# A change to a kernel

A Trainium2 kernel in Tile for eight cores. Each change is traced through the code before it is run; then its result is given, and at the end why.

## The inputs

From the reference program:

~~~python
D_MODEL = 1024
BATCH = 1
SEQ = 512
DEPTH = 1
DEC_BATCH = 1
DEC_SEQ = 256
PAST_LEN = 128
GRID_W = 64
EPS = 1e-6
POOL_WIDTH = D_MODEL // 2
POOL_WINDOWS = (2, 4, 8, 16)
POOL_GROUPS = len(POOL_WINDOWS)
POOL_GROUP_DIM = POOL_WIDTH // POOL_GROUPS
HEAD_DIM = 64
N_Q_HEADS = 8
N_KV_HEADS = 2
GQA_GROUP = N_Q_HEADS // N_KV_HEADS
ATTN_WIDTH = N_Q_HEADS * HEAD_DIM
KV_WIDTH = N_KV_HEADS * HEAD_DIM
MIX_WIDTH = POOL_WIDTH + ATTN_WIDTH
IN_WIDTH = POOL_WIDTH + ATTN_WIDTH + 2 * KV_WIDTH
ROPE_HALF = HEAD_DIM // 2
ROPE_THETA = 10000.0
ATTN_SCALE = 1.0 / math.sqrt(HEAD_DIM)
Q_BLOCK = 128
PEER_HEADS = 8
PEER_NKEYS = 128
PEER_EXPERTS = PEER_NKEYS * PEER_NKEYS
PEER_KEY_DIM = 256
PEER_HALF = PEER_KEY_DIM // 2
PEER_TOPK = 16
PEER_CHUNK = 128
kernel_name = "hymba_pool_gqa_peer_encoder"
_drawn_inputs = setup_float32
def setup_float32(seed: int = 0) -> dict:
    key = jax.random.key(0)
    ks = jax.random.split(key, 15)
    f32 = jnp.float32
    nrm = lambda k, shape, s: jax.random.normal(k, shape, f32) * s
    return {
        "x_prompt": nrm(ks[0], (BATCH, SEQ, D_MODEL), 1.0),
        "x_sample": nrm(ks[1], (DEC_BATCH, DEC_SEQ, D_MODEL), 1.0),
        "norm1_g": 1.0 + nrm(ks[2], (DEPTH, D_MODEL), 0.02),
        "w_in": nrm(ks[3], (DEPTH, D_MODEL, IN_WIDTH), D_MODEL ** -0.5),
        "pool_w": nrm(ks[4], (DEPTH, POOL_GROUPS, POOL_GROUP_DIM, POOL_GROUP_DIM), POOL_GROUP_DIM ** -0.5),
        "pool_scale": 1.0 + nrm(ks[5], (DEPTH, POOL_WIDTH), 0.02),
        "q_norm_g": 1.0 + nrm(ks[6], (DEPTH, HEAD_DIM), 0.02),
        "k_norm_g": 1.0 + nrm(ks[7], (DEPTH, HEAD_DIM), 0.02),
        "w_out": nrm(ks[8], (DEPTH, MIX_WIDTH, D_MODEL), MIX_WIDTH ** -0.5),
        "norm2_g": 1.0 + nrm(ks[9], (DEPTH, D_MODEL), 0.02),
        "peer_wq": nrm(ks[10], (DEPTH, D_MODEL, PEER_HEADS * PEER_KEY_DIM), D_MODEL ** -0.5),
        "peer_subkeys": nrm(ks[11], (DEPTH, PEER_HEADS, 2, PEER_NKEYS, PEER_HALF), PEER_HALF ** -0.5),
        "peer_u": nrm(ks[12], (DEPTH, PEER_EXPERTS, D_MODEL), D_MODEL ** -0.5),
        "peer_v": nrm(ks[13], (DEPTH, PEER_EXPERTS, D_MODEL), PEER_HEADS ** -0.5),
    }
def setup_float32(seed=0):
    import zlib
    import numpy as np
    out = dict(_drawn_inputs(seed))
    spreads = {}
    factors = {'norm1_g': 2.779, 'pool_scale': 8.216, 'q_norm_g': 8.0, 'k_norm_g': 8.0, 'norm2_g': 21.362}
    for name, (base, spread) in spreads.items():
        noise = np.random.default_rng([zlib.crc32(name.encode()), seed]).standard_normal(out[name].shape)
        drawn = base * np.exp(spread * noise) if base else spread * noise
        out[name] = __import__('jax').numpy.asarray(drawn.astype(out[name].dtype))
    for name, factor in factors.items():
        out[name] = (out[name] * factor).astype(out[name].dtype)
    return out
def setup_inputs():
    return {k: jnp.asarray(v).astype(jnp.bfloat16) for k, v in setup_float32(0).items()}
~~~

## The kernel

This version passes the check below. Parts that the changes do not touch are left out, as marked.

~~~python
import numpy as np
from concourse import mybir, bass
F32 = mybir.dt.float32
F16 = mybir.dt.float16
BF16 = mybir.dt.bfloat16
I32 = mybir.dt.int32
ALU = mybir.AluOpType
ACTF = mybir.ActivationFunctionType
AX = mybir.AxisListType
GROUPS = [list(range(8))]
NC = 8
PP, SS = 64, 32
T = PP + SS
EPS = 1e-6
WINDOWS = (2, 4, 8, 16)
STAIR = ((0, 1, 16), (1, 2, 8), (2, 4, 5), (4, 8, 3), (8, 16, 1))
NCAND = sum((a1 - a0) * n for a0, a1, n in STAIR)
def input_shard_spec():
    chip = ("core_a", "core_b", "hbm")
    return {
        "peer_wq": (None, None, chip),
        "peer_subkeys": (None, chip, None, None, None),
        "peer_u": (None, chip, None),
        "peer_v": (None, chip, None),
    }
def rope_tables():
    inv = 1.0 / (10000.0 ** (np.arange(0, 32, 2, dtype=np.float32) / 32))
    tab = np.zeros((NC, T, 128), np.float32)
    for c in range(NC):
        pos = np.concatenate([PP * c + np.arange(PP), SS * c + np.arange(SS)])
        row, col = (pos // 64).astype(np.float32), (pos % 64).astype(np.float32)
        ar, ac = row[:, None] * inv, col[:, None] * inv
        cos = np.concatenate([np.cos(ar), np.cos(ar), np.cos(ac), np.cos(ac)], 1)
        sin = np.concatenate([-np.sin(ar), np.sin(ar), -np.sin(ac), np.sin(ac)], 1)
        tab[c] = np.concatenate([cos, sin], 1)
    return tab
def band_tables():
    tab = np.zeros((NC, 128, 4, T), np.float32)
    for c in range(NC):
        for n, own, base_row, halo_row, col0 in ((512, PP, 0, T, 0), (256, SS, PP, T + 16, PP)):
            start = own * c
            where = {start + i: base_row + i for i in range(own)}
            for i in range(8):
                if start - 8 + i >= 0:
                    where[start - 8 + i] = halo_row + i
                if start + own + i < n:
                    where[start + own + i] = halo_row + 8 + i
            for g, w in enumerate(WINDOWS):
                for i in range(own):
                    t = start + i
                    lo, hi = max(t - w // 2, 0), min(t + w - w // 2, n)
                    for s in range(lo, hi):
                        tab[c, where[s], g, col0 + i] += 1.0 / (hi - lo)
                    tab[c, base_row + i, g, col0 + i] -= 1.0
    return tab.astype(np.float16)
def const_table():
    tab = np.zeros((NC, 128, 192 + 128), np.float32)
    tab[:, :, 0:192] = band_tables().reshape(NC, 128, 4 * T).view(np.float32)
    tab[:, 0:T, 192:320] = rope_tables()
    return tab
def bc(ap, shape, axis):
    return ap.unsqueeze(axis).to_broadcast(shape)
def kernel(tc, ins, outs):
    nc = tc.nc
    v, s, g, pe, sp = nc.vector, nc.scalar, nc.gpsimd, nc.tensor, nc.sync
    const_d = nc.inline_tensor(const_table(), name="const_tab")
    id16_d = nc.inline_tensor(np.eye(128, dtype=np.float16), name="id16_tab")
    xp, xs_in = ins["x_prompt"], ins["x_sample"]
    w_in, w_out, wq = ins["w_in"], ins["w_out"], ins["peer_wq"]
    pool_w, sk, u, vv = ins["pool_w"], ins["peer_subkeys"], ins["peer_u"], ins["peer_v"]
    from contextlib import ExitStack
    with ExitStack() as es:
        cp = es.enter_context(tc.sbuf_pool(name="const", bufs=1))
        big = es.enter_context(tc.sbuf_pool(name="big", bufs=1))
        pa = es.enter_context(tc.psum_pool(name="psA", bufs=2))
        pb = es.enter_context(tc.psum_pool(name="psB", bufs=4))
        kvP_all = big.tile([128, 2, NC, PP], F16, name="kvP_all")
        kvS_all = big.tile([128, 2, NC, SS], F16, name="kvS_all")
        xnP_all = big.tile([128, NC, 8, PP], F16, name="xnP_all")
        xnS_all = big.tile([128, NC, 8, SS], F16, name="xnS_all")
        sel = big.tile([128, 3, T], F16, name="sel")
        G_all = [big.tile([128, NC, 256], F16, name=f"G_all{j}") for j in range(6)]
        rcv = [big.tile([128, NC, 128], F16, name=f"rcv{j}") for j in range(6)]
# ... lines 84 to 89 left out
        sems = iter(cc.sems)
        def send(dst_ap, src_ap, **pat):
            sem = next(sems)
            n = cc.remote_dma_broadcast_einops(dst_ap, src_ap, remote_sem=sem, **pat)
            return lambda: cc.wait_inc(sem, n, acquire=[dst_ap])
        id16t = cp.tile([128, 128], F16, name="id16t")
        s.dma_start(out=id16t[:], in_=id16_d[:])
        id16 = id16t[:]
        grow = cp.tile([20, 128], BF16, name="grow")
        for i, (nm, n) in enumerate((("norm1_g", 8), ("norm2_g", 8), ("pool_scale", 4))):
            s.dma_start(out=grow[8 * i:8 * i + n, :], in_=ins[nm][0, :].rearrange("(k p) -> k p", p=128))
        s.preload_act_table_set("natural_log_exp_and_others")
        x = cp.tile([128, 1024], BF16, name="x")
        pid = sp.partition_id()
        sp.dma_start(out=x[0:PP, :], in_=xp[0, bass.ds(pid * PP, PP), :])
        sp.dma_start(out=x[PP:T, :], in_=xs_in[0, bass.ds(pid * SS, SS), :])
        wA = big.tile([128, 8, 1280], BF16, name="wA", tag="wA")
        wi_r = w_in[0].rearrange("(k p) n -> p k n", p=128)
        sp.dma_start(out=wA[:, :, 1024:1280], in_=wi_r[:, :, 1024:1280])
        for i in range(4):
            sp.dma_start(out=wA[:, 2 * i:2 * i + 2, 512:1024], in_=wi_r[:, 2 * i:2 * i + 2, 512:1024])
        qkg = cp.tile([T, 2, 64], BF16, name="qkg")
        g.dma_start(out=qkg[:, 1, :], in_=ins["k_norm_g"][0, :].partition_broadcast(T))
        g.dma_start(out=qkg[:, 0, :], in_=ins["q_norm_g"][0, :].partition_broadcast(T))
        pid = g.partition_id()
        ctab = cp.tile([128, 320], F32, name="ctab")
        g.dma_start(out=ctab[:], in_=const_d[bass.ds(pid, 1), :, :].rearrange("o p f -> (o p) f"))
        band = ctab[:, 0:192].bitcast(F16).rearrange("p (w f) -> p w f", w=4)
        rope = ctab[0:T, 192:320]
        left, right = (pid + 7) % 8, (pid + 1) % 8
        xh = cp.tile([32, 1024], BF16, name="xh")
        g.dma_start(out=xh[0:8, :], in_=xp[0, bass.ds(left * PP + PP - 8, 8), :])
        g.dma_start(out=xh[8:16, :], in_=xp[0, bass.ds(right * PP, 8), :])
        g.dma_start(out=xh[16:24, :], in_=xs_in[0, bass.ds(left * SS + SS - 8, 8), :])
        g.dma_start(out=xh[24:32, :], in_=xs_in[0, bass.ds(right * SS, 8), :])
        pw = cp.tile([128, 4, 128], BF16, name="pw")
        g.dma_start(out=pw[:], in_=pool_w[0].rearrange("g i o -> i g o"))
        u_r = u[0].rearrange("(a p) d -> p a d", p=128)
        uR = []
# ... lines 129 to 131 left out
        uR += [rcv[j][:].rearrange("p r f -> p (r f)").bitcast(BF16) for j in range(4)]
        def load_u(eng, i):
            if i < 6:
                f = G_all[i][:].rearrange("p r f -> p (r f)").bitcast(BF16).rearrange("p (a d) -> p a d", a=2)
                eng.dma_start(out=f, in_=u_r[:, 2 * i:2 * i + 2, :])
            else:
                for a in (2 * i, 2 * i + 1):
                    eng.dma_start(out=uR[a], in_=u_r[:, a, :])
        load_u(sp, 0)
        wB = big.tile([128, 8, 1024], BF16, name="wB", tag="wB")
        wo_r = w_out[0].rearrange("(k p) n -> p k n", p=128)
        wqt = big.tile([128, 8, 256], BF16, name="wqt")
        skR = big.tile([128, 2, 128], BF16, name="skR")
        eps = cp.tile([128, 1], F32, name="eps")
        v.memset(eps[:], EPS)
        ln64 = cp.tile([128, 1], F32, name="ln64")
        v.memset(ln64[:], -4.1588830833596715)
        ones = cp.tile([128, 128], BF16, name="ones")
        v.memset(ones[:], 1.0)
        idb = cp.tile([128, 128], BF16, name="idb")
        idf = cp.tile([128, 128], F32, name="idf")
        iota8 = cp.tile([128, 128, 8], F16, name="iota8")
        iotai = cp.tile([128, 4, 128], I32, name="iotai")
        uT = [big.tile([128, 8, 128], BF16, name=f"uT{a}") for a in range(16)]
        skT = big.tile([128, 2, 128], BF16, name="skT")
        half = [0]
        def fill(eng, n=1):
            for _ in range(n):
                a, h = divmod(half[0], 2)
                if a == 16:
                    return
                pt = pb.tile([128, 4, 128], BF16, name="ptu", tag="b")
                for k in range(4):
                    pe.transpose(pt[:, k, :], uR[a][:, (4 * h + k) * 128:(4 * h + k + 1) * 128], idb[:])
                (s.copy if eng is s else v.tensor_copy)(uT[a][:, 4 * h:4 * h + 4], pt[:])
                half[0] += 1
        x1s = cp.tile([128, T, 8], F32, name="x1s")
        xnTP = cp.tile([128, 8, PP], F16, name="xnTP")
        xnTS = cp.tile([128, 8, SS], F16, name="xnTS")
        kvT = [cp.tile([128, 2, n], F16, name=f"kvT{n}") for n in (PP, SS)]
        with tc.sbuf_pool(name="mixer", bufs=1) as mp:
            pg = pb.tile([128, 20], BF16, name="pg", tag="b")
            v.tensor_copy(idb[:], id16)
            pe.transpose(pg[:], grow[:], idb[0:20, 0:20])
            gT = cp.tile([128, 20], F32, name="gT")
            v.tensor_copy(gT[:], pg[:])
            g1, g2, psc = gT[:, 0:8], gT[:, 8:16], gT[:, 16:20]
            hT = []
            for i in (0, 1):
                xT = pb.tile([128, 4, T], F32, name="xT", tag="b")
                for k in range(4):
                    pe.matmul(xT[:, k, :], x[0:T, (4 * i + k) * 128:(4 * i + k + 1) * 128], id16[0:T, 0:T], start=True, stop=True)
                h = mp.tile([128, 4, T], F16, name=f"hT{i}")
                v.tensor_tensor(h[:], xT[:], bc(g1[:, 4 * i:4 * i + 4], [128, 4, T], 2), ALU.mult)
                hT.append(h)
            junk = mp.tile([128, 1024], BF16, name="junk")
            ss1 = mp.tile([T, 1], F32, name="ss1")
            s.activation(junk[0:T, :], x[0:T, :], ACTF.Square, accum_out=ss1[:])
            L1 = mp.tile([T, 1], F32, name="L1")
            s.activation(L1[:], ss1[:], ACTF.Ln, scale=1.0 / 1024, bias=eps[0:T, :])
            rsq = mp.tile([T, 1], F32, name="rsq")
            s.activation(rsq[:], L1[:], ACTF.Exp, scale=-1.0, bias=ln64[0:T, :])
            rs1 = mp.tile([T, 1], F32, name="rs1")
            s.activation(rs1[:], L1[:], ACTF.Exp, scale=-0.5)
            lrs = mp.tile([T, 1], F32, name="lrs")
            v.tensor_scalar(lrs[:], L1[:], -0.5, None, ALU.mult)
            tabs = [mp.tile([T, 2, 64], F32, name=f"tabs{i}") for i in (0, 1)]
            def make_tabs(i, sc):
                v.scalar_tensor_tensor(tabs[i][:, 0, :], rope[:, 0:64], sc, qkg[:, i, :], ALU.mult, ALU.mult)
                for b in (0, 1):
                    f = lambda ap, bb: ap.rearrange("p (c b f) -> p c b f", c=2, b=2)[:, :, bb, :]
                    v.scalar_tensor_tensor(f(tabs[i][:, 1, :], b), f(rope[:, 64:128], b), sc, f(qkg[:, i, :], 1 - b),
                                           ALU.mult, ALU.mult)
            make_tabs(1, 1.0)
            make_tabs(0, 0.125)
            zK = pb.tile([T, 256], F32, name="zK", tag="b")
            for k in range(8):
                pe.matmul(zK[:], hT[k // 4][:, k % 4, :], wA[:, k, 1024:1280], start=k == 0, stop=k == 7)
            def rope_parts(z, nh, ti, nm):
                t1 = mp.tile([T, nh, 64], F32, name="t1" + nm)
                t2 = mp.tile([T, nh, 64], F32, name="t2" + nm)
                for b in (0, 1):
                    f = lambda ap, bb: ap.rearrange("p (h c b f) -> p h c b f", c=2, b=2, f=16)[:, :, :, bb, :]
                    sn = f(tabs[ti][:, 1, :], b).to_broadcast([T, nh, 2, 16])
                    v.tensor_tensor(f(t2[:].rearrange("p h d -> p (h d)"), b), f(z, 1 - b), sn, ALU.mult)
                v.tensor_tensor(t1[:], z.rearrange("p (h d) -> p h d", d=64),
                                bc(tabs[ti][:, 0, :], [T, nh, 64], 1), ALU.mult)
                v.tensor_tensor(t1[:], t1[:], t2[:], ALU.add)
                return t1
            def head_scale(ss, nh, nm):
                rr = mp.tile([T, nh], F32, name="rr" + nm)
                s.activation(rr[:], ss, ACTF.Ln, scale=rsq[:], bias=eps[0:T, :])
                s.activation(rr[:], rr[:], ACTF.Exp, scale=-0.5, bias=lrs[:])
                return rr
            kv16 = mp.tile([T, 2, 128], F16, name="kv16")
            ssk = mp.tile([T, 2], F32, name="ssk")
# ... lines 228 to 231 left out
            tk = rope_parts(zK[:, 0:128], 2, 1, "k")
            v.tensor_tensor(kv16[:, 0, :].rearrange("p (h d) -> p h d", h=2), tk[:], bc(rrk[:], [T, 2, 64], 2), ALU.mult)
            zQ = pb.tile([T, 512], F32, name="zQ", tag="b")
            ptk = pb.tile([128, 2, T], F16, name="ptk", tag="b")
            for k in range(8):
                if k == 4:
                    for i in (0, 1):
                        pe.transpose(ptk[:, i, :], kv16[:, i, :], id16[0:T, 0:T])
                pe.matmul(zQ[:], hT[k // 4][:, k % 4, :], wA[:, k, 512:1024], start=k == 0, stop=k == 7)
            v.tensor_copy(kvT[0][:], ptk[:, :, 0:PP])
            s.copy(kvT[1][:], ptk[:, :, PP:T])
            wait_kv = [send(dst[:], kt[:], repeat="R p c t -> S p c R t") for dst, kt in zip((kvP_all, kvS_all), kvT)]
            g.dma_start(out=wA[:, :, 0:512], in_=wi_r[:, :, 0:512])
            for i in range(2):
                g.dma_start(out=wB[:, 4 * i:4 * i + 4, :], in_=wo_r[:, 4 * i:4 * i + 4, :])
            g.dma_start(out=wqt[:], in_=wq[0].rearrange("(k p) n -> p k n", p=128))
            load_u(g, 1)
            load_u(g, 2)
            g.iota(iotai[:], pattern=[[0, 4], [1, 128]], base=0, channel_multiplier=0)
            sqq = mp.tile([T, 8, 64], F32, name="sqq")
            s.activation(sqq[:], zQ[:].rearrange("p (h d) -> p h d", d=64), ACTF.Square)
            tq = rope_parts(zQ[:], 8, 0, "q")
            ssq = mp.tile([T, 8], F32, name="ssq")
            v.tensor_reduce(ssq[:], sqq[:], AX.X, ALU.add)
            rrq = head_scale(ssq[:], 8, "q")
            xhT = pb.tile([128, 8, 32], F32, name="xhT", tag="b")
            for k in range(8):
                pe.matmul(xhT[:, k, :], xh[:, k * 128:(k + 1) * 128], id16[0:32, 0:32], start=True, stop=True)
            ssh = mp.tile([128, 1], F32, name="ssh")
            s.activation(junk[T:128, :], xh[:], ACTF.Square, accum_out=ssh[T:128, :])
            rsh = mp.tile([128, 1], F32, name="rsh")
            s.activation(rsh[T:128, :], ssh[T:128, :], ACTF.Ln, scale=1.0 / 1024, bias=eps[T:128, :])
            s.activation(rsh[T:128, :], rsh[T:128, :], ACTF.Exp, scale=-0.5)
            q16 = mp.tile([T, 4, 2, 64], F16, name="q16")
            v.tensor_tensor(q16[:].rearrange("p j k d -> p k j d"), tq[:].rearrange("p (k j) d -> p k j d", k=2),
                            bc(rrq[:].rearrange("p (k j) -> p k j", k=2), [T, 2, 4, 64], 3), ALU.mult)
            fill(s, 2)
            ptq = pb.tile([128, 4, T], F16, name="ptq", tag="b")
            for j in range(4):
                pe.transpose(ptq[:, j, :], q16[:, j].rearrange("p k d -> p (k d)"), id16[0:T, 0:T])
            qTp = mp.tile([128, 4, PP], F16, name="qTp")
            qTs = mp.tile([128, 4, SS], F16, name="qTs")
            v.tensor_copy(qTp[:], ptq[:, :, 0:PP])
            s.copy(qTs[:], ptq[:, :, PP:T])
            hH = mp.tile([128, 8, 32], F16, name="hH")
            v.tensor_tensor(hH[:], xhT[:], bc(g1, [128, 8, 32], 2), ALU.mult)
            for w in wait_kv:
                w()
            S = []
            for kv in (0, 1):
                r = slice(kv * 64, kv * 64 + 64)
                for j in (0, 1):
                    ps = pa.tile([128, 512], F32, name="sp2", tag=f"a{j}")
                    pe.matmul(ps[:], qTp[r, 2 * j:2 * j + 2, :].rearrange("p h t -> p (h t)"),
                              kvP_all[r, 0].rearrange("p r t -> p (r t)"), start=True, stop=True)
                    S.append(ps[:])
            ptv = pb.tile([128, 6, 128], F16, name="ptv", tag="b")
# ... lines 289 to 292 left out
            for kv in (0, 1):
                r = slice(kv * 64, kv * 64 + 64)
                ps = pa.tile([128, 256], F32, name="sp3", tag=f"a{kv}")
# ... lines 296 to 298 left out
            V2 = mp.tile([128, 6, 2, 2, 64], F16, name="V2")
            ptv_r = ptv[:].rearrange("p b (k d) -> p b k d", k=2)
            nblk = [4, 4, 4, 4, 2, 2]
            p = [mp.tile([128, 128 * n], F16, name=f"p{i}") for i, n in enumerate(nblk)]
            PT = [mp.tile([128, n, 128], F16, name=f"PT{i}") for i, n in enumerate(nblk)]
            nm = [mp.tile([128, 1], F32, name=f"nm{i}") for i in range(6)]
            l = [mp.tile([128, 1], F32, name=f"l{i}") for i in range(6)]
            dg = [mp.tile([128, 128], F16, name=f"dg{i}") for i in range(6)]
            def smax(i):
                v.tensor_reduce(nm[i][:], S[i], AX.X, ALU.max, negate=True)
                s.activation(p[i][:], S[i], ACTF.Exp, bias=nm[i][:], accum_out=l[i][:])
            def diag(i):
                v.reciprocal(l[i][:], l[i][:])
                v.tensor_scalar(dg[i][:], id16, l[i][:], None, ALU.mult)
            def transp(i, eng):
                ps = pb.tile([128, nblk[i], 128], F32, name="ptp", tag="b")
                for b in range(nblk[i]):
                    pe.matmul(ps[:, b, :], p[i][:, b * 128:(b + 1) * 128], dg[i][:], start=True, stop=True)
                (s.copy if eng is s else v.tensor_copy)(PT[i][:], ps[:])
            smax(0)
            smax(1)
            diag(0)
            transp(0, s)
            smax(2)
            diag(1)
            transp(1, v)
            v.tensor_copy(V2[:, :, :, 1, :], ptv_r)
            s.copy(V2[:, :, :, 0, :], ptv_r)
            smax(3)
            diag(2)
            transp(2, s)
            zP = pb.tile([128, 512], F32, name="zP", tag="b")
            for k in range(8):
                pe.matmul(zP[0:T, :], hT[k // 4][:, k % 4, :], wA[:, k, 0:512], start=k == 0, stop=k == 7)
            for k in range(8):
                pe.matmul(zP[T:128, :], hH[:, k, :], wA[:, k, 0:512], start=k == 0, stop=k == 7)
            smax(4)
            diag(3)
            transp(3, v)
            zp16 = mp.tile([128, 512], F16, name="zp16")
            s.activation(zp16[0:T, :], zP[0:T, :], ACTF.Copy, scale=rs1[:])
            v.tensor_scalar(zp16[T:128, :], zP[T:128, :], rsh[T:128, :], None, ALU.mult)
            smax(5)
            diag(4)
            transp(4, s)
            dps = pb.tile([128, 4, T], F32, name="dps", tag="b")
            for w in range(4):
                pe.matmul(dps[:, w, :], zp16[:, w * 128:(w + 1) * 128], band[:, w, :], start=True, stop=True)
            diag(5)
            transp(5, v)
            dT = mp.tile([128, 4, T], F16, name="dT")
            s.copy(dT[:], dps[:])
            ops = pa.tile([128, 4, 2, 64], F32, name="ops", tag="a0")
            for i in range(4):
# ... lines 353 to 355 left out
            yps = pb.tile([128, 4, T], F32, name="yps", tag="b")
            for w in range(4):
                pe.matmul(yps[:, w, :], pw[:, w, :], dT[:, w, :], start=True, stop=True)
            ops2 = pa.tile([128, 2, 2, 2, 32], F32, name="ops2", tag="a1")
# ... lines 360 to 363 left out
            mixP = mp.tile([128, 4, T], F16, name="mixP")
            v.tensor_tensor(mixP[:], yps[:], bc(psc, [128, 4, T], 2), ALU.mult)
            mixA = mp.tile([128, 4, T], F16, name="mixA")
            for h in (0, 1):
                r = slice(h * 64, h * 64 + 64)
                (s.copy if h else v.tensor_copy)(mixA[r, :, 0:PP], ops[r, :, h, :])
# ... lines 370 to 373 left out
            x1T = [pa.tile([128, 4, 128], F32, name=f"x1T{i}", tag=f"a{i}") for i in (0, 1)]
            for db in range(8):
                pe.matmul(x1T[db // 4][:, db % 4, 0:T], x[0:T, db * 128:(db + 1) * 128], id16[0:T, 0:T], start=db % 4 == 0, stop=False)
            for db in range(8):
                for k in range(4):
                    pe.matmul(x1T[db // 4][:, db % 4, 0:T], wB[:, k, db * 128:(db + 1) * 128], mixP[:, k, :], start=False, stop=False)
            sqx = [mp.tile([128, 4, T], BF16, name=f"sqx{i}") for i in (0, 1)]
            xg = [mp.tile([128, 4, T], F32, name=f"xg{i}") for i in (0, 1)]
            ss2 = pb.tile([128, T], F32, name="ss2", tag="b")
# ... lines 383 to 391 left out
            rs2 = mp.tile([128, T], F32, name="rs2")
# ... lines 393 to 403 left out
        g.dma_start(out=skR[:], in_=sk[0, 0].rearrange("p k e -> k p e"))
        for i in range(3, 8):
            load_u(g, i)
        v_r = vv[0].rearrange("(a p) d -> p a d", p=128)
        vA = big.tile([128, 10, 1024], BF16, name="vA", tag="wA")
        for i in range(2):
            g.dma_start(out=vA[:, 5 * i:5 * i + 5, :], in_=v_r[:, 5 * i:5 * i + 5, :])
        vB = big.tile([128, 6, 1024], BF16, name="vB", tag="wB")
        g.dma_start(out=vB[:], in_=v_r[:, 10:16, :])
        g.iota(iota8[:], pattern=[[1, 128], [0, 8]], base=0, channel_multiplier=0, allow_small_or_imprecise_dtypes=True)
        def vblk(a):
            return vA[:, a, :] if a < 10 else vB[:, a - 10, :]
        while half[0] < 12:
            fill(s if half[0] % 2 else v)
        pts = pb.tile([128, 2, 128], BF16, name="skp", tag="b")
# ... lines 419 to 423 left out
        hidg = rp.tile([128, 16, 768], F16, name="hidg")
        wait_S()
        qT2 = rp.tile([128, 2, 768], F16, name="qT2")
        for hf in (0, 1):
            ps = pb.tile([128, 256], F32, name="qps", tag="b")
# ... lines 429 to 432 left out
        for hf in (0, 1):
            ps = pb.tile([128, 512], F32, name="qps", tag="b")
# ... lines 435 to 437 left out
        sE = rp.tile([128, 6, 2, 128], I32, name="sE")
        sv = rp.tile([128, 6, 2, 16], F32, name="sv")
        for i in range(3):
            ps = pb.tile([128, 2, 2, 128], F32, name="sps", tag="b")
# ... lines 442 to 449 left out
            tmp = [rp.tile([128, 128], F32, name="tmp", tag="tmp", bufs=4) for _ in rows]
# ... lines 451 to 456 left out
        def route():
            svi = sv[:].bitcast(I32)
            c1 = rp.tile([128, 6, 16], I32, name="c1")
            c2 = rp.tile([128, 6, 16], I32, name="c2")
            v.tensor_scalar(c1[:], svi[:, :, 0, :], 127, 7, ALU.bitwise_and, ALU.logical_shift_left)
            v.tensor_scalar(c2[:], svi[:, :, 1, :], 127, None, ALU.bitwise_and)
            mx = rp.tile([128, 6, 1], F32, name="mx")
            v.tensor_scalar(mx[:], sv[:, :, 0, 0:1], 1.0 / 64, None, ALU.add)
            d1 = rp.tile([128, 6, 16], F32, name="d1")
            d2 = rp.tile([128, 6, 16], F32, name="d2")
            v.tensor_tensor(d1[:], sv[:, :, 0, :], mx[:].to_broadcast([128, 6, 16]), ALU.subtract)
            v.tensor_tensor(d2[:], sv[:, :, 1, :], sv[:, :, 1, 0:1].to_broadcast([128, 6, 16]), ALU.subtract)
            cand = rp.tile([128, 6, NCAND], F32, name="cand")
            code = rp.tile([128, 6, NCAND], I32, name="code")
# ... lines 471 to 482 left out
            cv = rp.tile([128, 6, 16], F32, name="cv")
            rest = rp.tile([128, 6, NCAND], F32, name="rest")
# ... lines 485 to 491 left out
            cw = rp.tile([128, 6, 16], F32, name="cw")
            v.tensor_scalar(cw[:].bitcast(I32), cvi, -16384, 8192, ALU.bitwise_and, ALU.bitwise_or)
            s.activation(cw[:], cw[:], ACTF.Exp)
            ii = rp.tile([128, 2, 6, 16], I32, name="ii")
            v.tensor_scalar(ii[:, 0], cvi, 7, 127, ALU.logical_shift_right, ALU.bitwise_and)
            v.tensor_scalar(ii[:, 1], cvi, 127, None, ALU.bitwise_and)
            sel_t = rp.tile([128, 6, 3, 16], F16, name="sel_t")
            v.tensor_copy(sel_t[:, :, 0:2, :].rearrange("p h i k -> p i h k"), ii[:])
            zs = rp.tile([128, 6, 1], F32, name="zs")
# ... lines 501 to 503 left out
            pts = pb.tile([48, 6, 128], F16, name="pts", tag="b")
            for i in range(6):
                pe.transpose(pts[:, i, :], sel_t[:, i].rearrange("p i k -> p (i k)"), id16)
            selT = rp.tile([48, NC, T], F16, name="selT")
# ... lines 508 to 511 left out
        x1g = cp.tile([128, 6, 128], F32, name="x1g")
        waits = [None] * 6
        def gate_batches():
            for j in range(6):
                gs = big.tile([128, 128, 16], F16, name="gs", tag="uraw", bufs=3)
                for hf in (0, 1):
                    t0 = 16 * j + 8 * hf
                    oo = (rp, big)[hf].tile([128, 2, 128, 8], F16, name="oo", tag=("sE", "wqt")[hf])
# ... lines 520 to 524 left out
                    for q in (0, 1):
                        ps = pb.tile([128, 4, 128], F32, name="gps", tag="b")
# ... lines 527 to 534 left out
        for a in range(16):
            ps = pa.tile([128, 512], F32, name="hps", tag="a0")
# ... lines 537 to 544 left out
            ps = pa.tile([128, 256], F32, name="hps", tag="a1")
# ... lines 546 to 556 left out
            if a == 6:
                for jj in (0, 1):
                    ps = pb.tile([128, 3, 128], F32, name="xgp", tag="b")
# ... lines 560 to 562 left out
        def product(j):
            waits[j]()
            at = big.tile([128, 16, NC, 16], F16, name="at", tag="uraw", bufs=3)
            o = 16 * j if j < 4 else 16 * (j - 4)
            hv = hidg[:, :, 0:512] if j < 4 else hidg[:, :, 512:768]
            hv = hv.rearrange("p a (r t) -> p a r t", r=NC)[:, :, :, o:o + 16]
            gv = G_all[j][:].rearrange("p r (a t) -> p a r t", a=16)
            v.tensor_tensor(at[:], hv, gv, ALU.mult)
            return at
        def finish(j):
            rwaits[j]()
            sm = gp.tile([128, 128], F32, name="sm", tag="sm")
            v.tensor_reduce(sm[:], rcv[j][:].rearrange("p r c -> p c r"), AX.X, ALU.add)
            fin = gp.tile([128, 128], BF16, name="fin", tag="fin")
            v.tensor_tensor(fin[:], sm[:], x1g[:, j, :], ALU.add)
            return send(fin_all[j], fin[:], repeat="R p c -> S p R c")
        def store(j, w):
            w()
            o = outs[0][0] if j < 4 else outs[1][0]
            m = 16 * j if j < 4 else 16 * (j - 4)
            o = o.rearrange("(r m) (b c) -> m b r c", r=NC, b=8)[m:m + 16]
            sp.dma_start(out=o.rearrange("m b r c -> (m b) r c"), in_=fin_all[j])
        rwaits = [None] * 6
        at = product(0)
        pend = None
        for j in range(6):
            stage = big.tile([128, 1024], F16, name="stage", tag=f"uT{j}")
            nxt = product(j + 1) if j < 3 else None
            for h in (0, 1):
                ps = pa.tile([128, 512], F32, name="opsum", tag=f"a{h}")
# ... lines 593 to 598 left out
            if 3 <= j < 5:
                nxt = product(j + 1)
# ... lines 601 to 609 left out
~~~

## The check

Each version is built for the chip and then run in the instruction-level simulator with its race detector on. The run must end, and the outputs must be finite and agree with the reference within bounds. A version can fail by a data race, a semaphore race, a deadlock, NaN or inf, wrong values, a read of memory that it has not written, or a refusal by the build. The simulator fills memory that was never written with NaN and refuses most reads of bytes that still belong to an earlier tile. Tile gives a tile its slot at its first write; tiles of one tag take their slots in the order in which the code first writes them, while other ready work may be reordered; a deadlock over slots is found when the kernel is built.

## Change 1, to the kernel above

~~~diff
--- before.py
+++ after.py
@@ -53,17 +53,13 @@
                         tab[c, where[s], g, col0 + i] += 1.0 / (hi - lo)
                     tab[c, base_row + i, g, col0 + i] -= 1.0
     return tab.astype(np.float16)
-def const_table():
-    tab = np.zeros((NC, 128, 192 + 128), np.float32)
-    tab[:, :, 0:192] = band_tables().reshape(NC, 128, 4 * T).view(np.float32)
-    tab[:, 0:T, 192:320] = rope_tables()
-    return tab
 def bc(ap, shape, axis):
     return ap.unsqueeze(axis).to_broadcast(shape)
 def kernel(tc, ins, outs):
     nc = tc.nc
     v, s, g, pe, sp = nc.vector, nc.scalar, nc.gpsimd, nc.tensor, nc.sync
-    const_d = nc.inline_tensor(const_table(), name="const_tab")
+    rope_d = nc.inline_tensor(rope_tables(), name="rope_tab")
+    band_d = nc.inline_tensor(band_tables(), name="band_tab")
     id16_d = nc.inline_tensor(np.eye(128, dtype=np.float16), name="id16_tab")
     xp, xs_in = ins["x_prompt"], ins["x_sample"]
     w_in, w_out, wq = ins["w_in"], ins["w_out"], ins["peer_wq"]
@@ -95,10 +91,11 @@
         id16t = cp.tile([128, 128], F16, name="id16t")
         s.dma_start(out=id16t[:], in_=id16_d[:])
         id16 = id16t[:]
-        grow = cp.tile([20, 128], BF16, name="grow")
-        for i, (nm, n) in enumerate((("norm1_g", 8), ("norm2_g", 8), ("pool_scale", 4))):
-            s.dma_start(out=grow[8 * i:8 * i + n, :], in_=ins[nm][0, :].rearrange("(k p) -> k p", p=128))
+        pid = s.partition_id()
+        rope = cp.tile([T, 128], F32, name="rope")
+        s.dma_start(out=rope[:], in_=rope_d[bass.ds(pid, 1), :, :].rearrange("o p f -> (o p) f"))
         s.preload_act_table_set("natural_log_exp_and_others")
+        grow = [cp.tile([8, 128], BF16, name=f"grow{i}") for i in range(3)]
         x = cp.tile([128, 1024], BF16, name="x")
         pid = sp.partition_id()
         sp.dma_start(out=x[0:PP, :], in_=xp[0, bass.ds(pid * PP, PP), :])
@@ -108,20 +105,25 @@
         sp.dma_start(out=wA[:, :, 1024:1280], in_=wi_r[:, :, 1024:1280])
         for i in range(4):
             sp.dma_start(out=wA[:, 2 * i:2 * i + 2, 512:1024], in_=wi_r[:, 2 * i:2 * i + 2, 512:1024])
+        for i in range(2):
+            sp.dma_start(out=wA[:, 4 * i:4 * i + 4, 0:512], in_=wi_r[:, 4 * i:4 * i + 4, 0:512])
         qkg = cp.tile([T, 2, 64], BF16, name="qkg")
+        def load_g(i, nm, n):
+            g.dma_start(out=grow[i][0:n, :], in_=ins[nm][0, :].rearrange("(k p) -> k p", p=128))
+        load_g(0, "norm1_g", 8)
         g.dma_start(out=qkg[:, 1, :], in_=ins["k_norm_g"][0, :].partition_broadcast(T))
         g.dma_start(out=qkg[:, 0, :], in_=ins["q_norm_g"][0, :].partition_broadcast(T))
         pid = g.partition_id()
-        ctab = cp.tile([128, 320], F32, name="ctab")
-        g.dma_start(out=ctab[:], in_=const_d[bass.ds(pid, 1), :, :].rearrange("o p f -> (o p) f"))
-        band = ctab[:, 0:192].bitcast(F16).rearrange("p (w f) -> p w f", w=4)
-        rope = ctab[0:T, 192:320]
         left, right = (pid + 7) % 8, (pid + 1) % 8
         xh = cp.tile([32, 1024], BF16, name="xh")
         g.dma_start(out=xh[0:8, :], in_=xp[0, bass.ds(left * PP + PP - 8, 8), :])
         g.dma_start(out=xh[8:16, :], in_=xp[0, bass.ds(right * PP, 8), :])
         g.dma_start(out=xh[16:24, :], in_=xs_in[0, bass.ds(left * SS + SS - 8, 8), :])
         g.dma_start(out=xh[24:32, :], in_=xs_in[0, bass.ds(right * SS, 8), :])
+        band = cp.tile([128, 4, T], F16, name="band")
+        g.dma_start(out=band[:], in_=band_d[bass.ds(pid, 1), :, :, :].rearrange("o p w f -> (o p) w f"))
+        load_g(2, "pool_scale", 4)
+        load_g(1, "norm2_g", 8)
         pw = cp.tile([128, 4, 128], BF16, name="pw")
         g.dma_start(out=pw[:], in_=pool_w[0].rearrange("g i o -> i g o"))
         u_r = u[0].rearrange("(a p) d -> p a d", p=128)
@@ -137,7 +139,6 @@
             else:
                 for a in (2 * i, 2 * i + 1):
                     eng.dma_start(out=uR[a], in_=u_r[:, a, :])
-        load_u(sp, 0)
         wB = big.tile([128, 8, 1024], BF16, name="wB", tag="wB")
         wo_r = w_out[0].rearrange("(k p) n -> p k n", p=128)
         wqt = big.tile([128, 8, 256], BF16, name="wqt")
@@ -170,19 +171,21 @@
         xnTS = cp.tile([128, 8, SS], F16, name="xnTS")
         kvT = [cp.tile([128, 2, n], F16, name=f"kvT{n}") for n in (PP, SS)]
         with tc.sbuf_pool(name="mixer", bufs=1) as mp:
-            pg = pb.tile([128, 20], BF16, name="pg", tag="b")
             v.tensor_copy(idb[:], id16)
-            pe.transpose(pg[:], grow[:], idb[0:20, 0:20])
-            gT = cp.tile([128, 20], F32, name="gT")
-            v.tensor_copy(gT[:], pg[:])
-            g1, g2, psc = gT[:, 0:8], gT[:, 8:16], gT[:, 16:20]
+            def gain(i, n):
+                pg = pb.tile([128, n], BF16, name="pg", tag="b")
+                pe.transpose(pg[:], grow[i][0:n, :], idb[0:n, 0:n])
+                gT = cp.tile([128, n], F32, name=f"gT{i}")
+                v.tensor_copy(gT[:], pg[:])
+                return gT[:]
+            g1 = gain(0, 8)
             hT = []
             for i in (0, 1):
                 xT = pb.tile([128, 4, T], F32, name="xT", tag="b")
                 for k in range(4):
                     pe.matmul(xT[:, k, :], x[0:T, (4 * i + k) * 128:(4 * i + k + 1) * 128], id16[0:T, 0:T], start=True, stop=True)
-                h = mp.tile([128, 4, T], F16, name=f"hT{i}")
-                v.tensor_tensor(h[:], xT[:], bc(g1[:, 4 * i:4 * i + 4], [128, 4, T], 2), ALU.mult)
+                h = mp.tile([128, 4, 128], F16, name=f"hT{i}")
+                v.tensor_tensor(h[:, :, 0:T], xT[:], bc(g1[:, 4 * i:4 * i + 4], [128, 4, T], 2), ALU.mult)
                 hT.append(h)
             junk = mp.tile([128, 1024], BF16, name="junk")
             ss1 = mp.tile([T, 1], F32, name="ss1")
@@ -206,14 +209,16 @@
             make_tabs(0, 0.125)
             zK = pb.tile([T, 256], F32, name="zK", tag="b")
             for k in range(8):
-                pe.matmul(zK[:], hT[k // 4][:, k % 4, :], wA[:, k, 1024:1280], start=k == 0, stop=k == 7)
-            def rope_parts(z, nh, ti, nm):
+                pe.matmul(zK[:], hT[k // 4][:, k % 4, 0:T], wA[:, k, 1024:1280], start=k == 0, stop=k == 7)
+            def rope_parts(z, nh, ti, nm, between=None):
                 t1 = mp.tile([T, nh, 64], F32, name="t1" + nm)
                 t2 = mp.tile([T, nh, 64], F32, name="t2" + nm)
                 for b in (0, 1):
                     f = lambda ap, bb: ap.rearrange("p (h c b f) -> p h c b f", c=2, b=2, f=16)[:, :, :, bb, :]
                     sn = f(tabs[ti][:, 1, :], b).to_broadcast([T, nh, 2, 16])
                     v.tensor_tensor(f(t2[:].rearrange("p h d -> p (h d)"), b), f(z, 1 - b), sn, ALU.mult)
+                if between:
+                    between()
                 v.tensor_tensor(t1[:], z.rearrange("p (h d) -> p h d", d=64),
                                 bc(tabs[ti][:, 0, :], [T, nh, 64], 1), ALU.mult)
                 v.tensor_tensor(t1[:], t1[:], t2[:], ALU.add)
@@ -231,60 +236,74 @@
             s.activation(kv16[:, 1, :], zK[:, 128:256], ACTF.Copy, scale=rs1[:])
             tk = rope_parts(zK[:, 0:128], 2, 1, "k")
             v.tensor_tensor(kv16[:, 0, :].rearrange("p (h d) -> p h d", h=2), tk[:], bc(rrk[:], [T, 2, 64], 2), ALU.mult)
-            zQ = pb.tile([T, 512], F32, name="zQ", tag="b")
+            zQ = [pb.tile([T, 256], F32, name=f"zQ{hh}", tag="b") for hh in (0, 1)]
             ptk = pb.tile([128, 2, T], F16, name="ptk", tag="b")
             for k in range(8):
-                if k == 4:
+                if k == 6:
                     for i in (0, 1):
                         pe.transpose(ptk[:, i, :], kv16[:, i, :], id16[0:T, 0:T])
-                pe.matmul(zQ[:], hT[k // 4][:, k % 4, :], wA[:, k, 512:1024], start=k == 0, stop=k == 7)
+                rhs = wA[:, k, 512:1024].rearrange("p (k hh n) -> p hh k n", k=2, hh=2)
+                for hh in (0, 1):
+                    pe.matmul(zQ[hh][:], hT[k // 4][:, k % 4, 0:T], rhs[:, hh], start=k == 0, stop=k == 7)
             v.tensor_copy(kvT[0][:], ptk[:, :, 0:PP])
             s.copy(kvT[1][:], ptk[:, :, PP:T])
+            v.memset(uR[0][0:1, 0:1], 0.0)
             wait_kv = [send(dst[:], kt[:], repeat="R p c t -> S p c R t") for dst, kt in zip((kvP_all, kvS_all), kvT)]
-            g.dma_start(out=wA[:, :, 0:512], in_=wi_r[:, :, 0:512])
+            load_u(sp, 0)
             for i in range(2):
-                g.dma_start(out=wB[:, 4 * i:4 * i + 4, :], in_=wo_r[:, 4 * i:4 * i + 4, :])
-            g.dma_start(out=wqt[:], in_=wq[0].rearrange("(k p) n -> p k n", p=128))
-            load_u(g, 1)
-            load_u(g, 2)
+                sp.dma_start(out=wB[:, 4 * i:4 * i + 4, :], in_=wo_r[:, 4 * i:4 * i + 4, :])
+            sp.dma_start(out=wqt[:], in_=wq[0].rearrange("(k p) n -> p k n", p=128))
+            sp.dma_start(out=skR[:], in_=sk[0, 0].rearrange("p k e -> k p e"))
+            for i in (1, 2, 3, 4):
+                load_u(sp, i)
             g.iota(iotai[:], pattern=[[0, 4], [1, 128]], base=0, channel_multiplier=0)
-            sqq = mp.tile([T, 8, 64], F32, name="sqq")
-            s.activation(sqq[:], zQ[:].rearrange("p (h d) -> p h d", d=64), ACTF.Square)
-            tq = rope_parts(zQ[:], 8, 0, "q")
-            ssq = mp.tile([T, 8], F32, name="ssq")
-            v.tensor_reduce(ssq[:], sqq[:], AX.X, ALU.add)
-            rrq = head_scale(ssq[:], 8, "q")
+            g.iota(iota8[:], pattern=[[1, 128], [0, 8]], base=0, channel_multiplier=0, allow_small_or_imprecise_dtypes=True)
             xhT = pb.tile([128, 8, 32], F32, name="xhT", tag="b")
             for k in range(8):
                 pe.matmul(xhT[:, k, :], xh[:, k * 128:(k + 1) * 128], id16[0:32, 0:32], start=True, stop=True)
+            qTp = [mp.tile([128, 2, PP], F16, name=f"qTp{hh}") for hh in (0, 1)]
+            qTs = mp.tile([128, 4, SS], F16, name="qTs")
+            ssq = [mp.tile([T, 4], F32, name=f"ssq{hh}") for hh in (0, 1)]
+            q16 = [mp.tile([T, 2, 2, 64], F16, name=f"q16{hh}") for hh in (0, 1)]
+            sqq = [mp.tile([T, 4, 64], F32, name=f"sqq{hh}") for hh in (0, 1)]
+            for hh in (0, 1):
+                s.activation(sqq[hh][:], zQ[hh][:].rearrange("p (h d) -> p h d", d=64), ACTF.Square)
+            zP = pb.tile([128, 512], F32, name="zP", tag="b")
+            for hh in (0, 1):
+                tq = rope_parts(zQ[hh][:], 4, 0, f"q{hh}", lambda: v.tensor_reduce(ssq[hh][:], sqq[hh][:], AX.X, ALU.add))
+                rrq = head_scale(ssq[hh][:], 4, f"q{hh}")
+                v.tensor_tensor(q16[hh][:].rearrange("p j k d -> p k j d"), tq[:].rearrange("p (k j) d -> p k j d", k=2),
+                                bc(rrq[:].rearrange("p (k j) -> p k j", k=2), [T, 2, 2, 64], 3), ALU.mult)
+                if hh == 0:
+                    for i in (0, 1):
+                        v.tensor_tensor(hT[i][:, :, T:128], xhT[:, 4 * i:4 * i + 4], bc(g1[:, 4 * i:4 * i + 4], [128, 4, 32], 2), ALU.mult)
+                    for k in range(6):
+                        pe.matmul(zP[:], hT[k // 4][:, k % 4, :], wA[:, k, 0:512], start=k == 0, stop=False)
+            for hh in (0, 1):
+                ptq = pb.tile([128, 2, T], F16, name="ptq", tag="b")
+                for j in range(2):
+                    pe.transpose(ptq[:, j, :], q16[hh][:, j].rearrange("p k d -> p (k d)"), id16[0:T, 0:T])
+                (s.copy if hh else v.tensor_copy)(qTp[hh][:], ptq[:, :, 0:PP])
+                (s.copy if hh else v.tensor_copy)(qTs[:, 2 * hh:2 * hh + 2, :], ptq[:, :, PP:T])
+                if hh == 0:
+                    for k in (6, 7):
+                        pe.matmul(zP[:], hT[k // 4][:, k % 4, :], wA[:, k, 0:512], start=False, stop=k == 7)
             ssh = mp.tile([128, 1], F32, name="ssh")
             s.activation(junk[T:128, :], xh[:], ACTF.Square, accum_out=ssh[T:128, :])
-            rsh = mp.tile([128, 1], F32, name="rsh")
-            s.activation(rsh[T:128, :], ssh[T:128, :], ACTF.Ln, scale=1.0 / 1024, bias=eps[T:128, :])
-            s.activation(rsh[T:128, :], rsh[T:128, :], ACTF.Exp, scale=-0.5)
-            q16 = mp.tile([T, 4, 2, 64], F16, name="q16")
-            v.tensor_tensor(q16[:].rearrange("p j k d -> p k j d"), tq[:].rearrange("p (k j) d -> p k j d", k=2),
-                            bc(rrq[:].rearrange("p (k j) -> p k j", k=2), [T, 2, 4, 64], 3), ALU.mult)
-            fill(s, 2)
-            ptq = pb.tile([128, 4, T], F16, name="ptq", tag="b")
-            for j in range(4):
-                pe.transpose(ptq[:, j, :], q16[:, j].rearrange("p k d -> p (k d)"), id16[0:T, 0:T])
-            qTp = mp.tile([128, 4, PP], F16, name="qTp")
-            qTs = mp.tile([128, 4, SS], F16, name="qTs")
-            v.tensor_copy(qTp[:], ptq[:, :, 0:PP])
-            s.copy(qTs[:], ptq[:, :, PP:T])
-            hH = mp.tile([128, 8, 32], F16, name="hH")
-            v.tensor_tensor(hH[:], xhT[:], bc(g1, [128, 8, 32], 2), ALU.mult)
+            rs0 = mp.tile([128, 1], F32, name="rs0")
+            s.activation(rs0[T:128, :], ssh[T:128, :], ACTF.Ln, scale=1.0 / 1024, bias=eps[T:128, :])
+            s.activation(rs0[T:128, :], rs0[T:128, :], ACTF.Exp, scale=-0.5)
+            s.copy(rs0[0:T, :], rs1[:])
             for w in wait_kv:
                 w()
-            S = []
-            for kv in (0, 1):
-                r = slice(kv * 64, kv * 64 + 64)
-                for j in (0, 1):
-                    ps = pa.tile([128, 512], F32, name="sp2", tag=f"a{j}")
-                    pe.matmul(ps[:], qTp[r, 2 * j:2 * j + 2, :].rearrange("p h t -> p (h t)"),
+            S = [None] * 4
+            for j in (0, 1):
+                for kv in (0, 1):
+                    r = slice(kv * 64, kv * 64 + 64)
+                    ps = pa.tile([128, 512], F32, name="sp2", tag=f"a{kv}")
+                    pe.matmul(ps[:], qTp[j][r].rearrange("p h t -> p (h t)"),
                               kvP_all[r, 0].rearrange("p r t -> p (r t)"), start=True, stop=True)
-                    S.append(ps[:])
+                    S[2 * kv + j] = ps[:]
             ptv = pb.tile([128, 6, 128], F16, name="ptv", tag="b")
             for b in range(4):
                 pe.transpose(ptv[:, b, :], kvP_all[:, 1, 2 * b:2 * b + 2, :].rearrange("p r t -> p (r t)"), id16)
@@ -315,68 +334,64 @@
                 for b in range(nblk[i]):
                     pe.matmul(ps[:, b, :], p[i][:, b * 128:(b + 1) * 128], dg[i][:], start=True, stop=True)
                 (s.copy if eng is s else v.tensor_copy)(PT[i][:], ps[:])
+            g2, psc = gain(1, 8), gain(2, 4)
             smax(0)
+            smax(2)
+            zp16 = mp.tile([128, 512], F16, name="zp16")
+            s.activation(zp16[:], zP[:], ACTF.Copy, scale=rs0[:])
+            diag(0)
+            transp(0, v)
             smax(1)
-            diag(0)
-            transp(0, s)
-            smax(2)
-            diag(1)
-            transp(1, v)
-            v.tensor_copy(V2[:, :, :, 1, :], ptv_r)
-            s.copy(V2[:, :, :, 0, :], ptv_r)
-            smax(3)
             diag(2)
             transp(2, s)
-            zP = pb.tile([128, 512], F32, name="zP", tag="b")
-            for k in range(8):
-                pe.matmul(zP[0:T, :], hT[k // 4][:, k % 4, :], wA[:, k, 0:512], start=k == 0, stop=k == 7)
-            for k in range(8):
-                pe.matmul(zP[T:128, :], hH[:, k, :], wA[:, k, 0:512], start=k == 0, stop=k == 7)
-            smax(4)
-            diag(3)
-            transp(3, v)
-            zp16 = mp.tile([128, 512], F16, name="zp16")
-            s.activation(zp16[0:T, :], zP[0:T, :], ACTF.Copy, scale=rs1[:])
-            v.tensor_scalar(zp16[T:128, :], zP[T:128, :], rsh[T:128, :], None, ALU.mult)
-            smax(5)
-            diag(4)
-            transp(4, s)
             dps = pb.tile([128, 4, T], F32, name="dps", tag="b")
             for w in range(4):
                 pe.matmul(dps[:, w, :], zp16[:, w * 128:(w + 1) * 128], band[:, w, :], start=True, stop=True)
+            smax(3)
+            dT = mp.tile([128, 4, T], F16, name="dT")
+            s.copy(dT[:], dps[:])
+            diag(1)
+            transp(1, v)
+            yps = pb.tile([128, 4, T], F32, name="yps", tag="b")
+            for w in range(4):
+                pe.matmul(yps[:, w, :], pw[:, w, :], dT[:, w, :], start=True, stop=True)
+            s.copy(V2[:, :, :, 0, :], ptv_r)
+            smax(4)
+            diag(3)
+            transp(3, s)
+            mixP = mp.tile([128, 4, T], F16, name="mixP")
+            v.tensor_tensor(mixP[:], yps[:], bc(psc, [128, 4, T], 2), ALU.mult)
+            smax(5)
+            v.tensor_copy(V2[:, :, :, 1, :], ptv_r)
+            diag(4)
+            transp(4, s)
             diag(5)
             transp(5, v)
-            dT = mp.tile([128, 4, T], F16, name="dT")
-            s.copy(dT[:], dps[:])
             ops = pa.tile([128, 4, 2, 64], F32, name="ops", tag="a0")
-            for i in range(4):
+            ops2 = pa.tile([128, 2, 2, 2, 32], F32, name="ops2", tag="a1")
+            x1T = [pa.tile([128, 4, 128], F32, name=f"x1T{i}", tag=f"a{i}") for i in (0, 1)]
+            def early(db):
+                pe.matmul(x1T[db // 4][:, db % 4, 0:T], x[0:T, db * 128:(db + 1) * 128], id16[0:T, 0:T], start=db % 4 == 0, stop=False)
+                for k in range(4):
+                    pe.matmul(x1T[db // 4][:, db % 4, 0:T], wB[:, k, db * 128:(db + 1) * 128], mixP[:, k, :], start=False, stop=False)
+            for n, i in enumerate((0, 2, 1, 3)):
                 for b in range(4):
                     pe.matmul(ops[:, i].rearrange("p h t -> p (h t)"), V2[:, b, i // 2].rearrange("p r d -> p (r d)"),
                               PT[i][:, b, :], start=b == 0, stop=b == 3)
-            yps = pb.tile([128, 4, T], F32, name="yps", tag="b")
-            for w in range(4):
-                pe.matmul(yps[:, w, :], pw[:, w, :], dT[:, w, :], start=True, stop=True)
-            ops2 = pa.tile([128, 2, 2, 2, 32], F32, name="ops2", tag="a1")
+            mixA = mp.tile([128, 4, T], F16, name="mixA")
+            for h in (0, 1):
+                r = slice(h * 64, h * 64 + 64)
+                (s.copy if h else v.tensor_copy)(mixA[r, :, 0:PP], ops[r, :, h, :])
             for kv in (0, 1):
                 for b in range(2):
                     pe.matmul(ops2[:, kv].rearrange("p a h t -> p (a h t)"), V2[:, 4 + b, kv].rearrange("p r d -> p (r d)"),
                               PT[4 + kv][:, b, :], start=b == 0, stop=b == 1)
-            mixP = mp.tile([128, 4, T], F16, name="mixP")
-            v.tensor_tensor(mixP[:], yps[:], bc(psc, [128, 4, T], 2), ALU.mult)
-            mixA = mp.tile([128, 4, T], F16, name="mixA")
-            for h in (0, 1):
-                r = slice(h * 64, h * 64 + 64)
-                (s.copy if h else v.tensor_copy)(mixA[r, :, 0:PP], ops[r, :, h, :])
+            for db in range(8):
+                early(db)
             for h in (0, 1):
                 r = slice(h * 64, h * 64 + 64)
                 (s.copy if h else v.tensor_copy)(
                     mixA[r, :, PP:T].rearrange("p (k a) t -> p k a t", k=2), ops2[r, :, :, h, :])
-            x1T = [pa.tile([128, 4, 128], F32, name=f"x1T{i}", tag=f"a{i}") for i in (0, 1)]
-            for db in range(8):
-                pe.matmul(x1T[db // 4][:, db % 4, 0:T], x[0:T, db * 128:(db + 1) * 128], id16[0:T, 0:T], start=db % 4 == 0, stop=False)
-            for db in range(8):
-                for k in range(4):
-                    pe.matmul(x1T[db // 4][:, db % 4, 0:T], wB[:, k, db * 128:(db + 1) * 128], mixP[:, k, :], start=False, stop=False)
             sqx = [mp.tile([128, 4, T], BF16, name=f"sqx{i}") for i in (0, 1)]
             xg = [mp.tile([128, 4, T], F32, name=f"xg{i}") for i in (0, 1)]
             ss2 = pb.tile([128, T], F32, name="ss2", tag="b")
@@ -401,16 +416,15 @@
                     wait_P = send(xnP_all[:], xnTP[:], repeat="R p k t -> S p R k t")
             for i in (0, 1):
                 s.copy(x1s[:, :, 4 * i:4 * i + 4].rearrange("p t b -> p b t"), x1T[i][:, :, 0:T])
-        g.dma_start(out=skR[:], in_=sk[0, 0].rearrange("p k e -> k p e"))
-        for i in range(3, 8):
-            load_u(g, i)
+        v.memset(uR[10][0:1, 0:1], 0.0)
+        for i in range(5, 8):
+            load_u(sp, i)
         v_r = vv[0].rearrange("(a p) d -> p a d", p=128)
         vA = big.tile([128, 10, 1024], BF16, name="vA", tag="wA")
         for i in range(2):
-            g.dma_start(out=vA[:, 5 * i:5 * i + 5, :], in_=v_r[:, 5 * i:5 * i + 5, :])
+            sp.dma_start(out=vA[:, 5 * i:5 * i + 5, :], in_=v_r[:, 5 * i:5 * i + 5, :])
         vB = big.tile([128, 6, 1024], BF16, name="vB", tag="wB")
-        g.dma_start(out=vB[:], in_=v_r[:, 10:16, :])
-        g.iota(iota8[:], pattern=[[1, 128], [0, 8]], base=0, channel_multiplier=0, allow_small_or_imprecise_dtypes=True)
+        sp.dma_start(out=vB[:], in_=v_r[:, 10:16, :])
         def vblk(a):
             return vA[:, a, :] if a < 10 else vB[:, a - 10, :]
         while half[0] < 12:
@@ -587,7 +601,7 @@
         pend = None
         for j in range(6):
             stage = big.tile([128, 1024], F16, name="stage", tag=f"uT{j}")
-            nxt = product(j + 1) if j < 3 else None
+            nxt = product(j + 1) if j < 5 else None
             for h in (0, 1):
                 ps = pa.tile([128, 512], F32, name="opsum", tag=f"a{h}")
                 for a in range(16):
@@ -596,8 +610,6 @@
                     if j == 0 and a % 4 == 3:
                         next(gb)
                 (v.tensor_copy if h else s.copy)(stage[:, h * 512:(h + 1) * 512], ps[:])
-            if 3 <= j < 5:
-                nxt = product(j + 1)
             at = nxt
             rwaits[j] = send(rcv[j][:], stage[:], rearrange="R (S q) (b c) -> S (q b) R c", sizes={"b": 8})
             if j:
~~~

### Trace

1. Hunks in order.
 - The constant table splits into `rope_d` and `band_d`; new tiles `rope`, `band` and `grow[0..2]`.
 - `wA[:, :, 0:512]` loads on `sp` early; gains load on `g`; `load_u(sp, 0)` moves later.
 - `gain` makes three `pg` tiles (tag "b") and three `gT`; `hT` widens to 128 columns.
 - `rope_parts` gets a callback. `zQ` becomes two tiles. Weight loads move to `sp`, behind a memset of `uR[0]`.
 - `xhT` fills `hT[:, :, T:128]`; one 128-row `zP` replaces two; `fill(s, 2)` goes; `S` is filled by index.
 - Softmax order, `early`, and ops/x1T (tags a0, a1) are reordered.
 - The late `u` and `v` loads move to `sp` behind a memset of `uR[10]`; `product(j + 1)` moves to the top of each trip.

2. Tables. `rope` is [96,128] from one core's `rope_tables`; `band` is [128,4,96] fp16, the shape of the old bitcast view. `make_tabs` reads `rope[:, 0:64]` and `rope[:, 64:128]`, matching the cos/sin concatenation. Both are indexed by the issuing engine's own `partition_id()`. `grow[2][0:4]` is written by `load_g(2, "pool_scale", 4)`, and `gain(2, 4)` transposes exactly `grow[2][0:4, :]`. `g2, psc = gain(1, 8), gain(2, 4)` precedes `mixP` and the omitted uses of `g2` near the norm. No unwritten row is read.

3. Query split. 512 columns are viewed as (k=2, hh=2, n=128), so `rhs[:, 0]` holds heads 0,1,4,5 and `rhs[:, 1]` heads 2,3,6,7. In `q16[hh]`, (k j) with k=2 maps the four heads to group k, member 2·hh+j. `qTp[hh]` then has partitions (k d) and two heads. `S[2 * kv + j]` gets heads 4kv+2j and 4kv+2j+1, which `ops[:, i]` expects through `i // 2` as kv. Is the moving operand legal? It has partition dim 128 and free [2,128], steps 256 and 1, so 256 elements against a 256-column output. It is one start and step/count pairs along the partition, the encoding the Trainium skill's SBUF page describes; 256 is below the 512 limit. Whether the builder insists on equal rank cannot be read here, so a small doubt remains.

4. `ssq` callback: the lambda names `hh`, but `between()` runs inside the same trip, so trip 0 reduces `sqq[0]` and trip 1 `sqq[1]`. Both Square activations come earlier.

5. Wide `hT`. Columns 0:96 come from `xT`; columns 96:128 are written for i=0,1 from `xhT` under `hh == 0`, before the first `zP` matmul. zK and zQ read `0:T` only. `zP` runs k=0..5, then k=6,7 after the first `ptq`, with `start` only at k=0; `ptq` is another tile, hence another bank, and its clear does not touch `zP`. Scale: `rs0[0:T]` is a copy of `rs1`, and `rs0[T:128]` comes from `ssh`, so the activation over 128 partitions reads written values. Starts 0 and 96 are quadrant starts.

6. Tag "b", four slots. pg, xT0, xT1, zK fill them. zQ0 takes pg's, freed by the gT copy; zQ1 and ptk take those freed by the `hT` writes; xhT needs zK's, freed by rope and the kv copies. zP needs one more: ptk is freed by the two `kvT` copies. ptq0 and ptq1 follow from xhT and the zQ tiles, whose readers need neither. ptv takes another. With zP and ptv held, the two later pg tiles reuse the ptq slots. Then ptp0, ptp2, dps, ptp1, yps, ptp3: with ptv and yps both held, two slots still rotate, and `mixP` reads yps needing only `psc`. Could V2's late copies close a circle? The ACT copy of V2 follows transp(1) and the vector one precedes diag(4); neither waits on a tile that needs ptv's slot. No cycle.

7. Tags a0/a1, two slots each. a0 takes S0, S1, S4, ops, x1T0; a1 takes S2, S3, S5, ops2, x1T1. S4 waits on smax(0), S5 on smax(2), ops on smax(1), ops2 on smax(3), x1T0 on smax(4), x1T1 on smax(5); all precede and none depends on a later tile. The lines adding S4 and S5 are left out; the printed `S.append` form of the old list leaves indices 4 and 5 free after four entries. The `x1T` tiles are created before the ops matmuls, but their first write is in `early`, after ops2's, so slot order matches.

8. `x1T` accumulation is now interleaved. At db=0 `start` clears the bank's bits and four wB products add; at db=1 the identity product has `start=False` over columns whose bits are clear, so it overwrites, then adds. db=4 starts the other bank. No second clear falls inside an open sum, the idiom the skill's PSUM page permits for disjoint columns.

9. Moved loads. `memset(uR[0][0:1, 0:1])` is one bf16 element that the following `load_u(sp, 0)` overwrites, likewise `uR[10]`, which G_all[5] backs and `load_u(sp, 5)` covers. The index layout of uR 0..11 rests on left-out lines, though the 12 entries agree with `uR += ` four more from rcv. i=1..4 and 5..7 complete the eight loads. `skR` is loaded once, before its use. vA on `sp` waits for wA's last reader, zP; nothing later on `sp` feeds zP. vB waits for wB's readers in `x1T` the same way. After `fill(s, 2)` goes, `while half[0] < 12` still ends at 12, so later counts are unchanged.

10. Do peers write G_all while `uR` is still read? Remote gate sends lie in left-out parts of `gate_batches`; the fills still stand ahead of routing in program order and their count at that point is the same. Printed lines show no weakened wait, though the guard itself is not visible.

11. Last loop. `next(gb)` runs only at j=0, so at j=3 no further gate batch is issued; `waits[4]` is already as final there as after the matmuls. at(3) is live, at(4) takes a second of three "uraw" slots, and at(2) frees the third. The vector evacuation of stage 3 now queues behind G_all[4]'s arrival, which depends on gate sends all issued by trip 0 on every core, not on stage. No circle.

12. Space: `grow` adds 512 bytes; hH's 512 offsets `hT`'s growth and `rope` plus `band` equals `ctab`. Growth is small.

13. Weighing: the riskiest new access is `zP` reading `hT[:, :, T:128]`, closed by the `tensor_tensor` from `xhT` directly before it. Residual doubt is the three-dimensional `rhs` and the unseen cross-core guard. The forecast is a pass.

Verdict before the run: it passes the check (chance of passing: 77 in 100).

### Result

The version deadlocked.

~~~text
concourse.bass_interp.DeadlockException: Deadlock detected!
Tile sp3_391 (needed by I-392, InstMatmult from kernel.py::315) is waiting for a slot of tag 'a0' of pool 'psA' (bufs=2); all of that tag's slots are held by sp2_376, sp2_380.
If the tiles on a line above must be live at the same time, raise bufs= for their tag or give some of them another tag.
Core 0, ins I-394, InstMatmult from kernel.py::315 deadlocked waiting for instruction I-392, InstMatmult from kernel.py::315 to start in instruction I-394
Core 0, ins I-427, InstMatmult from kernel.py::177 deadlocked waiting for instruction I-394, InstMatmult from kernel.py::315 to start in instruction I-427
Core 0, ins I-429, InstTensorCopy from kernel.py::179 deadlocked waiting for instruction I-427, InstMatmult from kernel.py::177 to complete in instruction I-429
Core 0, ins I-431, InstMatmult from kernel.py::177 deadlocked waiting for instruction I-427, InstMatmult from kernel.py::177 to start in instruction I-431
Core 0, ins I-433, InstTensorCopy from kernel.py::179 deadlocked waiting for instruction I-431, InstMatmult from kernel.py::177 to complete in instruction I-433
Core 0, ins I-433, InstTensorCopy from kernel.py::179 deadlocked waiting for instruction I-429, InstTensorCopy from kernel.py::179 to start in instruction I-433
Core 0, ins I-434, InstTensorReduce from kernel.py::327 deadlocked waiting for instruction I-433, InstTensorCopy from kernel.py::179 to start in instruction I-434
Core 0, ins I-435, InstActivation from kernel.py::328 deadlocked waiting for instruction I-434, InstTensorReduce from kernel.py::327 to complete in instruction I-435
Core 0, ins I-436, InstTensorReduce from kernel.py::327 deadlocked waiting for instruction I-434, InstTensorReduce 
~~~

## Trying a fix

`sp3_391` is S[4], the third tile of tag `a0`. Its matmul I-392 (line 315) needs a slot of `sp2_376` or `sp2_380`, S[0] and S[1]. The first is freed by `smax(0)`. The change put `g2, psc = gain(1, 8), gain(2, 4)` before `smax(0)`. TensorE therefore holds the transposes I-427 and I-431 (line 177) behind I-394 and I-392. The copies I-429 and I-433 (line 179) wait for them, and the reduction I-434 (line 327) stands behind I-433 on VectorE, with its exponential I-435 (line 328) next. That closes the circle; the message is cut at I-436. A repair can put both `gT` copies behind the reductions of S[0] and S[2], since S[5] likewise needs the slot of S[2] or S[3]. Gains before the S matmuls would also do; moving one line below `smax(2)` leaves the earlier TensorE order alone.

~~~diff
--- before.py
+++ after.py
@@ -335,7 +335,7 @@
                     pe.matmul(ps[:, b, :], p[i][:, b * 128:(b + 1) * 128], dg[i][:], start=True, stop=True)
                 (s.copy if eng is s else v.tensor_copy)(PT[i][:], ps[:])
-            g2, psc = gain(1, 8), gain(2, 4)
             smax(0)
             smax(2)
+            g2, psc = gain(1, 8), gain(2, 4)
             zp16 = mp.tile([128, 512], F16, name="zp16")
             s.activation(zp16[:], zP[:], ACTF.Copy, scale=rs0[:])
~~~

Both reductions now need only finished `sp2` matmuls, so S[4] and S[5] get their slots before the gain transposes. In tag `b`, `zP` and `ptv` hold two slots and the two `pg` tiles take the others; the copies precede `diag(0)`, so `ptp` can follow. `psc` still precedes `mixP`. No tile or byte is added. The remaining risk is a fault that the deadlock hid, such as the moved loads or the unseen cross-core ordering of `G_all`. Chance of passing: 80 in 100.

The patched version passed the check.

The pass confirms that the order of the two gains against the first reductions was the fault, and that no second one was hidden from the check; the patched version was not run on a chip. The patch cures the fault and adds no wait beyond the moved line, giving up only the gains' place ahead of `smax(0)`. What the try says of putting the copies behind the reductions applies only while the gain transposes stay behind the `sp3` matmuls on TensorE. That the `sp3` tiles become `S[4]` and `S[5]` rests on left-out lines and is likely.

## Why change 1 failed

The deciding rule comes from the code and the message: `psA` has `bufs=2`, and an instruction does not start before the one ordered ahead of it on its engine. Where the order on the engines is fixed, as here, a matmul that waits for a PSUM slot may be followed on TensorE only by work that the slot's reader does not need, directly or through its own queue. In the kernel before the change, the one gain transpose stood at the start of the mixer, ahead of every score tile, so that rule held.

On a chip. The build stops while the instructions are being ordered, so no program exists and nothing reaches a chip.

The trace in hindsight. Step 7 went wrong. It says "S4 waits on smax(0)" and "all precede and none depends on a later tile". `smax(0)` does not precede the S4 matmul, nor `smax(2)` the S5 matmul: the printed `sp3` loop comes before the definition and first call of `smax`. What had to be checked was whether anything between that loop and `smax(0)` makes VectorE wait for TensorE work queued behind `sp3`.

Step 2 looked at the added `gain` line only for what it reads and for its readers, and step 6 only for its tag "b" slots; neither placed it in the two engine queues. The patched version passed with that line moved and nothing else changed, so no other doubt of the trace turned into a fault in the check.

To carry over. When a change puts a TensorE result, and a read of it on the engine of a slot's reader, between a matmul that waits for that PSUM slot and the reader that frees it, follow both engine queues as well as the slot counts. A slot sum that closes for each tag separately does not rule out a circle that runs through queue order.
